# A change to a kernel

A Trainium2 kernel in raw Bass for eight cores. Each change is traced through the code before it is run; then its result is given, and at the end why.

## The inputs

From the reference program:

~~~python
D_MODEL = 1024
BATCH = 1
SEQ = 512
DEPTH = 2
N_HEADS = 16
D_NOPE = 64
D_V = 64
D_CQ = 256
D_CKV = 128
IDX_HEADS = 8
IDX_DIM = 64
TOPK_MAX = 256
Q_BLOCK = 128
W_IN_COLS = D_CQ + D_CKV + IDX_DIM + IDX_HEADS
CONV_WIDTH = 31
D_FF = 4 * D_MODEL
NUM_BUCKETS = 32
MAX_EXACT = 16
MAX_DISTANCE = 128
EPS = 1e-6
N_ATTN_LAYERS = (DEPTH + 1) // 2
N_CONV_LAYERS = DEPTH // 2
kernel_name = "dsa_conformer_interleaved_hybrid"
_drawn_inputs = setup_inputs
def setup_inputs(seed: int = 0) -> dict:
    key = jax.random.key(seed)
    ks = iter(jax.random.split(key, 32))
    nrm = lambda shape, scale: jax.random.normal(next(ks), shape, jnp.float32) * scale
    gain = lambda shape: 1.0 + 0.05 * jax.random.normal(next(ks), shape, jnp.float32)
    nA, nB, D = N_ATTN_LAYERS, N_CONV_LAYERS, D_MODEL
    return {
        "x": nrm((BATCH, SEQ, D), 1.0),
        "norm_mix": gain((DEPTH, D)),
        "norm_mlp": gain((DEPTH, D)),
        "norm_final": gain((D,)),
        "rel_bias": nrm((NUM_BUCKETS, N_HEADS), 0.5),
        "attn_w_in": nrm((nA, D, W_IN_COLS), D ** -0.5),
        "attn_q_norm": gain((nA, D_CQ)),
        "attn_kv_norm": gain((nA, D_CKV)),
        "attn_kidx_norm": gain((nA, IDX_DIM)),
        "attn_w_qidx": nrm((nA, D_CQ, IDX_HEADS * IDX_DIM), D_CQ ** -0.5),
        "attn_w_uq": nrm((nA, D_CQ, N_HEADS * D_NOPE), D_CQ ** -0.5),
        "attn_w_uk": nrm((nA, D_CKV, N_HEADS, D_NOPE), D_CKV ** -0.5),
        "attn_w_uv": nrm((nA, D_CKV, N_HEADS, D_V), D_CKV ** -0.5),
        "attn_w_o": nrm((nA, N_HEADS * D_V, D), (N_HEADS * D_V) ** -0.5),
        "conv_w_pw1": nrm((nB, D, 2 * D), D ** -0.5),
        "conv_b_pw1": nrm((nB, 2 * D), 0.02),
        "conv_w_dw": nrm((nB, CONV_WIDTH, D), CONV_WIDTH ** -0.5),
        "conv_b_dw": nrm((nB, D), 0.02),
        "conv_ln_g": gain((nB, D)),
        "conv_ln_b": nrm((nB, D), 0.02),
        "conv_w_pw2": nrm((nB, D, D), D ** -0.5),
        "conv_b_pw2": nrm((nB, D), 0.02),
        "mlp_w_up": nrm((DEPTH, D, D_FF), D ** -0.5),
        "mlp_w_down": nrm((DEPTH, D_FF, D), D_FF ** -0.5),
    }
def setup_inputs(seed=0):
    import zlib
    import numpy as np
    out = dict(_drawn_inputs(seed))
    spreads = {}
    factors = {'attn_kv_norm': 3.133,
     'conv_b_pw1': 6.557,
     'conv_b_dw': 3.889,
     'conv_ln_b': 7.811,
     'conv_b_pw2': 4.455,
     'conv_ln_g': 3.833}
    for name, (base, spread) in spreads.items():
        noise = np.random.default_rng([zlib.crc32(name.encode()), seed]).standard_normal(out[name].shape)
        drawn = base * np.exp(spread * noise) if base else spread * noise
        out[name] = __import__('jax').numpy.asarray(drawn.astype(out[name].dtype))
    for name, factor in factors.items():
        out[name] = (out[name] * factor).astype(out[name].dtype)
    return out
~~~

## The kernel

This version passes the check below. Parts that the changes do not touch are left out, as marked.

~~~python
from contextlib import ExitStack
import concourse.bass as bass
from concourse import mybir
from concourse.alu_op_type import AluOpType as ALU
F32 = mybir.dt.float32
ACT = mybir.ActivationFunctionType
AXIS = mybir.AxisListType
CORES = 8
P = 128
SEQ, D, D_FF = 512, 1024, 4096
KT = D // P
HEADS, D_HEAD = 16, 64
# ... lines 13 to 19 stand in the diff
EPS = 1e-6
MASKED, NOT_YET, TAKEN = -1e30, -3e38, -3.4e38
OWN = SEQ // CORES
HALO = 32
ROWS = OWN + HALO
KB = SEQ // P
NEAR = SEQ - ROWS - MAX_DISTANCE
BAND = SEQ - NEAR
REV = ROWS - 1 + BAND
X_PARTS = ((0, 1), (1, 2), (2, 4), (4, 6), (6, 7), (7, 8))
X_PART = tuple(i for i, (first, end) in enumerate(X_PARTS) for _ in range(first, end))
# ... lines 31 to 38 left out
RING, EARLY = 18, 10
def mlp_chunk(layer, kind, j):
    first = (C_MLP0, C_MLP1)[layer]
    if kind == "up":
        return first + (4 * j if j < 2 else 8 * j - 8)
    return first + min(8 * j + 12, 8 * GROUPS - 4 * (GROUPS - j))
V_MIX0, V_MLP0, V_MIX1, V_MLP1, V_QN, V_BDW, V_LNG, V_LNB, V_DW = 0, 8, 16, 24, 32, 34, 42, 50, 58
# ... lines 46 to 60 stand in the diff
    with ctx:
        def sb(name, shape, dt=F32):
            return ctx.enter_context(nc.sbuf_tensor(name, shape, dt))
        def sem(name):
            return ctx.enter_context(nc.semaphore(name))
        ring = sb("ring", [P, RING, CHUNK])
        attn_b = sb("attn_b", [P, 4096])
# ... lines 68 to 74 stand in the diff
        ps = ctx.enter_context(nc.psum_tensor("ps", [P, 8, 512], F32))
        def tiles(ap, n):
            return ap.rearrange("p (k n) -> p k n", n=n)
        attn_a = ring[:, EARLY:RING, :].rearrange("p c n -> p (c n)")
        band = tiles(attn_a[0:ROWS, 0:HEADS * BAND], BAND)
# ... lines 80 to 95 stand in the diff
        caus = sc[0:ROWS, 4608:5120]
        rows_rsum = tiles(sc[:, 512:704], ROWS)
        sqk, ssum = tiles(sc[:, 0:1024], SEQ), sc[:, 1024:1536]
        junk = sc[:, 2304:3328]
        relb, onehot, revs = sc[0:NB, 3328:3344], sc[0:NB, 3344:3344 + REV], sc[0:HEADS, 3840:3840 + REV]
# ... lines 101 to 108 left out
        uT, conv, dev, dsq = tiles(sc[:, 4096:4864], ROWS), sc[:, 0:512], sc[:, 512:1024], sc[:, 1024:1536]
        act_taps, tap_sums, products = ([t[:, 512 * i:512 * i + 512].rearrange("p (m j n) -> p m j n", m=2, n=OWN) for i in r]
                                        for t, r in ((attn_b, range(ACT_PLACES)), (attn_b, range(ACT_PLACES, ACT_PLACES + 2)),
                                                     (sa, range(2))))
        z, sz, squares = sc[:, 2560:3072], sc[:, 3072:3584], sc[:, 2560:3584]
# ... lines 114 to 121 stand in the diff
        rsum = tiles(sc[0:ROWS, 704:960], P)
        ms, rr = [small[0:ROWS, 120 + i:121 + i] for i in range(4)], [small[0:ROWS, 124 + i:125 + i] for i in range(4)]
# ... lines 124 to 144 stand in the diff
                "halo_mm", "chain", "glu_mm", "glu_own_rdy", "glu_halo_rdy", "gate_rdy", "u_rdy", "ut_mm", "tap", "mean_mm",
                "dev_rdy", "dsq_rdy", "var_mm", "z_rdy", "silu_rdy", "table_rdy", "act_taps_rdy",
                "conv_rdy", "val_mm", "val_rdy", "inv_rdy", "root_rdy", "ones_rdy", "y_rdy", "nfin_in",
                "batch_summed", "parts_rdy", "pick_rdy", "pick_mm", "rr2_rdy"))
        x_in = [sem(f"x_in{i}") for i in range(len(X_PARTS))]
        ring_in = [sem(f"ring_in{i}") for i in range(RING)]
        def col(v, k=0):
            return vec[:, v + k:v + k + 1]
# ... lines 153 to 165 left out
        def slot_free(sp, c):
            if c >= RING:
                sp.wait_ge(used, c - RING + 1)
            elif c >= EARLY + 6:
                sp.wait_ge(pv_mm, HEADS // 2)
# ... lines 171 to 189 stand in the diff
            sp.dma_start(rev_dram.ap(), revs).then_inc(rev_out, 16)
            sp.wait_ge(rev_out, 16)
            skewed = bass.AP(tensor=rev_dram, offset=0, ap=[[1, ROWS], [REV, HEADS], [1, BAND]])
            sp.dma_start(band[:, :, :], skewed).then_inc(band_in, 16)
            for c in range(CHUNKS):
                slot_free(sp, c)
                sp.dma_start(at(c), weights[c]).then_inc(ring_in[c % RING], 16)
                if c == C_MLP0 + 12:
                    sp.wait_ge(x_rdy, 2)
                    sp.dma_start(bp2, b_pw2).then_inc(bias_in, 16)
                    sp.dma_start(nfin, norm_final.to_broadcast([OWN, D])).then_inc(nfin_in, 16)
            sp.wait_ge(y_rdy, 2)
            sp.dma_start(out, y).then_inc(out_done, 16)
            sp.wait_ge(out_done, 16)
        @block.gpsimd
        def _(pool):
            pool.memset(ident[:, :], 0.0).then_inc(const_rdy, 1)
            pool.memset(ones[:, :], 1.0).then_inc(const_rdy, 1)
            pool.wait_ge(const_rdy, 2)
            pool.affine_select(out=ident[:, :], in_=ident[:, :], compare_op=ALU.not_equal, fill=1.0, base=0,
                               pattern=[[-1, P]], channel_multiplier=1).then_inc(const_rdy, 1)
            for k in range(KT):
                pool.wait_ge(sqk_rdy, k + 1)
                if k == 0:
                    pool.tensor_scalar(ssum, sqk[:, 0, :], 1.0, 1.0, ALU.mult, ALU.mult).then_inc(ssum_add, 1)
# ... lines 215 to 220 stand in the diff
                pool.tensor_tensor(lg[:, h, NEAR:SEQ], lg[:, h, NEAR:SEQ], band[:, h, :], ALU.add).then_inc(bias_added, 1)
        @block.scalar
        def _(act):
            roots = [0]
            def square_root(dst, src):
                roots[0] += 1
                act.wait_ge(inv_rdy, roots[0])
                act.activation(dst, src, ACT.Sqrt).then_inc(root_rdy, 1)
            act.dma_start(gain[:, :], first_gain).then_inc(gain_in, 16)
            act.dma_start(relb, rel_bias).then_inc(rel_in, 16)
            act.dma_start(onehot, buckets).then_inc(rel_in, 16)
            def load_table(function):
                tables[0] += 1
                act.activation(small[:, 231:232], ones[:, 0:1], function).then_inc(table_rdy, 1)
# ... lines 235 to 296 stand in the diff
                    act.activation(lg[:, t, :], lg[:, t, :], ACT.Exp, bias=nmax[:, t:t + 1],
                                   accum_out=sums[:, t:t + 1]).then_inc(ex_rdy, 1)
                h = t - 2
                if h >= 0:
# ... lines 301 to 303 left out
                    act.activation(pT[:, h % 4, :], ps[:, h % 2, 0:KB * ROWS], ACT.Copy).then_inc(pt_rdy, 1)
            def norm_stat(n, rows):
                act.wait_ge(x_rdy, 2 * n + 2)
                act.activation(squares[0:rows, :] if n else junk[0:rows, :], x[0:rows, :], ACT.Square, scale=D ** -0.5,
                               accum_out=ms[n][0:rows, :]).then_inc(ss_rdy, 1)
# ... lines 309 to 354 left out
            def multiply_taps(g, number):
# ... lines 356 to 358 left out
                for m in range(2):
                    for j in range(BATCH):
                        i = BATCH * number + j
                        last = act.activation(act_taps[batch % ACT_PLACES][:, m, j, :], uT[:, 2 * g + m, i:i + OWN], ACT.Identity,
                                              scale=col(V_DW, TAPS * (2 * g + m) + i), bias=0.0 if i else col(V_BDW, 2 * g + m))
# ... lines 364 to 388 left out
            for half in range(2):
                t = slice(512 * half, 512 * half + 512)
                act.wait_ge(x_rdy, 7 + half)
                act.activation(last_squares[:, half, :], x[0:OWN, t], ACT.Square, scale=D ** -0.5,
                               accum_out=ms3[half]).then_inc(ss_rdy, 1)
            square_root(root10[0:OWN, 0:1], inv10[0:OWN, 0:1])
            act.wait_ge(rr_rdy, 5)
            act.activation(y[:, 512:1024], y[:, 512:1024], ACT.Copy, scale=rr[3][0:OWN, :]).then_inc(y_rdy, 1)
        @block.vector
        def _(dve):
            links = [0]
            def link(ins):
                links[0] += 1
                ins.then_inc(chain, 1)
                dve.wait_ge(chain, links[0])
            roots = [0]
            def inverse_root(dst, v, i, y, t):
                roots[0] += 1
                dve.reciprocal(i, v).then_inc(inv_rdy, 1)
                dve.wait_ge(root_rdy, roots[0])
                link(dve.tensor_tensor(t, y, y, ALU.mult))
                link(dve.tensor_tensor(t, t, v, ALU.mult))
                link(dve.tensor_scalar(t, t, -0.5, 1.5, ALU.mult, ALU.add))
                return dve.tensor_tensor(dst, y, t, ALU.mult)
            def row_inverse_root(dst, mean_square, rows):
# ... lines 414 to 422 stand in the diff
                pick_rdy, 1)
            dve.tensor_copy(tiles(pick[OWN:ROWS, :], HALO),
# ... lines 425 to 470 stand in the diff
                dve.match_replace(score, m8, score, TAKEN).then_inc(taken, 1)
                dve.wait_ge(taken, 2 * r + 2)
            dve.tensor_scalar(score, score, TAKEN, MASKED, ALU.not_equal, ALU.mult).then_inc(mask_rdy, 1)
            dve.wait_ge(mask_rdy, 1)
            dve.tensor_tensor(score, score, caus, ALU.add).then_inc(mask_rdy, 1)
            dve.wait_ge(mask_rdy, 2)
            for t in range(HEADS + 4):
                if t < HEADS:
# ... lines 479 to 482 left out
                    dve.tensor_scalar(nmax[:, t:t + 1], rmax[:, t:t + 1], -1.0, None, ALU.mult).then_inc(nm_rdy, 1)
# ... lines 484 to 558 left out
            def multiply(g, number):
                dst = products[number % 2] if number else tap_sums[g % 2]
                i = VECTOR_BATCHES[number]
                dve.tensor_tensor(dst[:, :, 0:min(BATCH, TAPS - i), :], *windows(g, i), ALU.mult).then_inc(tap, 1)
            def add(g, number, after):
# ... lines 564 to 622 left out
            for half in range(2):
                t = slice(512 * half, 512 * half + 512)
                dve.scalar_tensor_tensor(x[0:OWN, t], own_half(half), rr[2][0:OWN, :], x[0:OWN, t], ALU.mult,
                                         ALU.add).then_inc(x_rdy, 1)
            dve.wait_ge(nfin_in, 16)
            for half in range(2):
                t = slice(512 * half, 512 * half + 512)
                dve.wait_ge(x_rdy, 7 + half)
                last = dve.tensor_tensor(y[:, t], x[0:OWN, t], nfin[:, t], ALU.mult)
# ... lines 632 to 636 left out
            dve.tensor_scalar(y[:, 0:512], y[:, 0:512], rr[3][0:OWN, :], None, ALU.mult).then_inc(y_rdy, 1)
        @block.tensor
        def _(pe):
            def keep_clock(pause, bank):
                for _ in range(PAUSES[pause]):
# ... lines 642 to 678 stand in the diff
                                         stop=k == 1)
# ... lines 680 to 726 stand in the diff
            def values(pair):
                pe.wait_ge(pt_rdy, 2 * pair + 2)
                if pair >= 2:
                    pe.wait_ge(o_rdy, pair - 1)
# ... lines 731 to 737 left out
            def inverse_sums(pair):
# ... lines 739 to 741 left out
                pe.transpose(ps[:, 4 + pair % 2, 0:ROWS], rsum[:, pair % 2, :], ident[0:ROWS, 0:ROWS]).then_inc(ot_mm, 1)
# ... lines 743 to 753 left out
            def out_rows(pair, rows):
                w, first, last = tiles(at(C_WO + pair // 2), D)[:, pair % 2, :], pair == 0, pair == KT - 1
# ... lines 756 to 831 left out
            def mlp(layer):
# ... lines 833 to 853 left out
                def own_side(j, f):
                    first = P * (f % 4) + OWN * (f // 4)
                    return hid_own[j % 2][:, first:first + OWN]
                def halo_side(j, f):
                    first = P * (f % 2) + HALO * (f // 2)
# ... lines 859 to 908 left out
            def by_channel(g):
# ... lines 910 to 913 left out
                dst = values_and_gates(g)
# ... lines 915 to 969 left out
def kernel(**inputs):
# ... lines 971 to 976 left out
    def by_partition(w):
        return _np.ascontiguousarray(w.reshape(-1, P, w.shape[-1]).transpose(1, 0, 2))
# ... lines 979 to 993 left out
    def cols(v):
        return v.reshape(-1, P).T
    w_in = a["attn_w_in"][0]
    c_q, c_kv, k_idx, w_idx = _np.split(w_in, [D_CQ, D_CQ + D_CKV, D_CQ + D_CKV + IDX_DIM], axis=1)
    vectors = [cols(a["norm_mix"][0]), cols(a["norm_mlp"][0]), cols(a["norm_mix"][1]), cols(a["norm_mlp"][1]),
# ... lines 999 to 1002 left out
    near = NB // 2
    large = near + (_np.log(_np.maximum(dist, 1).astype(_np.float32) / near) / _np.float32(_math.log(MAX_DISTANCE / near))
                    * (NB - near)).astype(_np.int32)
    bucket = _np.where(dist < near, dist, _np.minimum(large, NB - 1))
# ... lines 1007 to 1019 stand in the diff
    for core in range(CORES):
        newest = OWN * core + OWN - 1
        keys = _np.zeros((SEQ, D), _np.float32)
        keys[SEQ - 1 - newest:] = xs[:newest + 1]
        own = _np.ascontiguousarray(keys[::-1][:ROWS])
# ... lines 1025 to 1035 stand in the diff
    program(nc, *args)
    r = _run(nc, maps, core_ids=list(range(CORES)))
    return _np.concatenate([r.results[c]["out"][::-1] for c in range(CORES)])[None]
~~~

## The check

Each version is built for the chip and then run in the instruction-level simulator with its race detector on. The run must end, and the outputs must be finite and agree with the reference within bounds. A version can fail by a data race, a semaphore race, a deadlock, NaN or inf, wrong values, a read of memory that it has not written, or a refusal by the build. The simulator fills memory that was never written with NaN and refuses most reads of bytes that still belong to an earlier tile.

## Change 1, to the kernel above

~~~diff
--- before.py
+++ after.py
@@ -13,7 +13,9 @@
 D_CQ, D_CKV = 256, 128
 IDX_HEADS, IDX_DIM = 8, 64
 W_IN = D_CQ + D_CKV + IDX_DIM + IDX_HEADS
-KV_COLS, OWN_COLS = D_CKV + IDX_DIM, D_CQ + IDX_HEADS
+KW_COLS = IDX_DIM + IDX_HEADS
+Q_COLS = KW_COLS + D_CQ
+G_QN, G_KIN, G_COLS = KT, KT + 2, KT + 3
 TOPK = min(256, SEQ // 4)
 NB, MAX_DISTANCE = 32, 128
 TAPS = 31
@@ -46,15 +48,17 @@
 V_KVN = V_DW + KT * TAPS
 V_KIN, V_PW1 = V_KVN + 1, V_KVN + 2
 V_HALO, V_ALL = V_PW1 + 2 * KT, V_PW1 + 2 * KT + 1
+SCORE_BANKS, LATENT_BANKS = (6, 7, 0, 1), (1, 0, 4, 3)
+VALUE_ORDER = tuple((kb, part) for part in range(2) for kb in range(KB))
 UNITS, BATCH, ACT_BATCHES, ACT_PLACES = 4, 4, 3, 6
 ACT_TAPS = BATCH * ACT_BATCHES
 VECTOR_BATCHES = tuple(range(ACT_TAPS, TAPS, BATCH))
 V_STEPS = 2 * len(VECTOR_BATCHES) - 1
 HALF = KT // 2
-PAUSES = {"first inputs": 8, "projection norms": 9, "key latents": 4, "index queries": 2, "exponentials": 8,
+PAUSES = {"first inputs": 8, "exponentials": 8,
           "first probabilities": 3, "deviations": 5, "gated rows": 14, "second pointwise sums": 8,
           "attention's sums": 6, "first MLP's sums": 4}
-def program(nc, keys_t, own_x, causal, first_gain, vectors, w_in, rel_bias, buckets, w_qidx, w_uq, w_uk, w_uv,
+def program(nc, first_in, own_x, causal, first_gain, vectors, rel_bias, buckets, w_qidx, w_uq, w_uk, w_uv,
             b_pw2, norm_final, weights, out):
     rev_dram = nc.dram_tensor("reversed_bias", (HEADS, REV), F32, kind="Internal")
     ctx = ExitStack()
@@ -68,7 +72,7 @@
         sa = sb("sa", [P, 4096])
         sc = sb("sc", [P, 5120])
         x = sb("x", [ROWS, D])
-        vec, gain = sb("vec", [P, V_ALL]), sb("gain", [P, KT])
+        vec, gain = sb("vec", [P, V_ALL]), sb("gain", [P, G_COLS])
         ident = sb("ident", [P, P])
         ones = sb("ones", [P, P])
         pick, small = sb("pick", [ROWS, P]), sb("small", [P, 240])
@@ -80,16 +84,17 @@
         ckv = tiles(attn_a[:, 3584:4096], P)
         lg = tiles(attn_a[0:ROWS, 4096:4096 + HEADS * SEQ], SEQ)
         val = tiles(attn_a[:, 12288:16384], HEADS * D_HEAD)
-        xkT, win = tiles(attn_a[:, 4096:8192], SEQ), tiles(attn_a[:, 8192:8192 + KT * W_IN], W_IN)
+        xin = tiles(attn_a[:, 4096:4096 + KT * (SEQ + W_IN)], SEQ + W_IN)
+        xkT, win = xin[:, :, 0:SEQ], xin[:, :, SEQ:SEQ + W_IN]
         wqidx, wuq = tiles(attn_a[:, 12288:13312], 512), tiles(attn_a[:, 13312:15360], 1024)
-        xoT = tiles(attn_a[:, 15360:15360 + KT * ROWS], ROWS)
         def own_keys(k):
             last = xkT[:, k, SEQ - 1:SEQ]
             return bass.AP(tensor=last.tensor, offset=last.offset, ap=[last.ap[0], [-1, ROWS]])
         wuk, wuv = tiles(attn_b[:, 0:1024], P), attn_b[:, 1024:2048]
         qlT, ckvT = tiles(attn_b[:, 2048:3584], ROWS), attn_b[:, 3584:4096]
         qiT, qhT, cqT = tiles(sa[:, 0:384], ROWS), tiles(sa[:, 384:1152], ROWS), tiles(sa[:, 1152:1344], ROWS)
-        cq, kid, kidT = sa[0:ROWS, 1344:1600], tiles(sa[:, 1600:2112], P), sa[:, 2112:2624]
+        wT, ksq, kidT = sa[IDX_DIM:KW_COLS, 1344:1344 + ROWS], sa[0:IDX_DIM, 1600:2112], sa[:, 2112:2624]
+        cqsq, rdiag, kvsq = sc[:, 1728:1920], tiles(attn_b[:, 2048:2560], P), tiles(attn_b[:, 2560:3072], P)
         relu_s = tiles(sa[0:ROWS, 2624:3648], SEQ)
         score = sc[0:ROWS, 0:512]
         pT, oT = tiles(sc[:, 1536:3072], KB * ROWS), tiles(sc[:, 3840:4608], ROWS)
@@ -114,8 +119,9 @@
         x3g = tiles(sc[:, 1536:2048], OWN)
         last_squares = tiles(sc[0:OWN, 0:1024], 512)
         y = sc[0:OWN, 3584:4608]
-        v5, ms9, v10, r10 = small[:, 0:5], small[:, 5:14], small[:, 14:24], small[:, 24:34]
-        sso = small[0:ROWS, 34:35]
+        ss5, ms5, v5, r5, y5, t5 = (small[:, 5 * i:5 * i + 5] for i in range(6))
+        ksum, v4, r4, y4, t4 = (small[:, 128 + 4 * i:132 + 4 * i] for i in range(5))
+        exponent, v10 = small[:, 32:37], small[:, 148:149]
         wsc = small[0:ROWS, 40:48]
         m8 = small[0:ROWS, 48:56]
         rmax, nmax, sums = (small[0:ROWS, 56 + 16 * i:72 + 16 * i] for i in range(3))
@@ -124,21 +130,23 @@
         ms3 = [small[0:OWN, 222 + i:223 + i] for i in range(2)]
         mean, rr2, rr_parts = small[:, 128:192], small[:, 232:234], small[0:ROWS, 234:236]
         inv, root, step = (sc[:, 1536 + OWN * i:1536 + OWN * i + OWN] for i in range(3))
-        inv10, root10, step10 = (small[:, 192 + 10 * i:202 + 10 * i] for i in range(3))
+        inv10, root10, step10 = (small[:, 192 + i:193 + i] for i in range(3))
         variance, rstd = sc[:, 1728:1792], sc[:, 4608:4672]
-        (vec_in, gain_in, own_rdy, xo_in, rel_in, caus_in, wq_in, wu_in, rev_out, band_in, bias_in, out_done, const_rdy,
-         win_rdy, sqk_rdy, ssum_add, ss_mm, rev_mm, rev_rdy, kv_mm, own_mm, stat_rdy, own_stat, ckv_rdy,
-         kid_rdy, cq_rdy, kT_mm, kT_rdy, cqT_mm, cqT_rdy, qi_mm, qi_rdy, qh_mm, qh_rdy, sc_mm, sc_relu, sc_acc, taken,
+        (vec_in, gain_in, xo_in, rel_in, caus_in, wq_in, wuq_in, wu_in, rev_out, band_in, bias_in, out_done, const_rdy,
+         win_rdy, ckvw_rdy, sqk_rdy, ssum_add, rev_mm, rev_rdy, cq_mm, kid_mm, kid_rdy, wT_rdy, wsc_mm, wsc_rdy, ksq_rdy, ksum_mm,
+         ksum_rdy, step4, r4_rdy, rdiag_rdy, scale_mm, scaled, cqsq_rdy, cqsum_mm, ckv_mm, stat_rdy, step5, r5_rdy, ckv_rdy,
+         kT_mm, kT_rdy, cqT_rdy, qi_mm, qi0_rdy, qi_rdy, qh_mm, qh_rdy, sc_mm, sc_relu, sc_acc, taken,
          mask_rdy, ql_mm, ql_rdy, lg_mm, lg_rdy, bias_added, lgd_rdy, nm_rdy, ex_rdy, rc_rdy, pt_mm, pt_rdy, pv_mm,
          o_rdy, ot_mm, rt_rdy, x_rdy, ss_rdy, rr_rdy, used, xt_mm, xg_rdy, relu_rdy, hid_rdy, ht_mm,
          halo_mm, chain, glu_mm, glu_own_rdy, glu_halo_rdy, gate_rdy, u_rdy, ut_mm, tap, mean_mm, dev_rdy, dsq_rdy,
          var_mm, z_rdy, silu_rdy, table_rdy, act_taps_rdy, conv_rdy, val_mm, val_rdy, inv_rdy, root_rdy,
          ones_rdy, y_rdy, nfin_in, batch_summed, parts_rdy, pick_rdy, pick_mm, rr2_rdy) = (
             sem(name) for name in (
-                "vec_in", "gain_in", "own_rdy", "xo_in", "rel_in", "caus_in", "wq_in", "wu_in", "rev_out", "band_in", "bias_in",
-                "out_done", "const_rdy", "win_rdy", "sqk_rdy", "ssum_add", "ss_mm", "rev_mm", "rev_rdy",
-                "kv_mm", "own_mm", "stat_rdy", "own_stat", "ckv_rdy", "kid_rdy", "cq_rdy", "kT_mm", "kT_rdy",
-                "cqT_mm", "cqT_rdy", "qi_mm", "qi_rdy", "qh_mm", "qh_rdy", "sc_mm", "sc_relu", "sc_acc", "taken",
+                "vec_in", "gain_in", "xo_in", "rel_in", "caus_in", "wq_in", "wuq_in", "wu_in", "rev_out", "band_in", "bias_in",
+                "out_done", "const_rdy", "win_rdy", "ckvw_rdy", "sqk_rdy", "ssum_add", "rev_mm", "rev_rdy", "cq_mm", "kid_mm",
+                "kid_rdy", "wT_rdy", "wsc_mm", "wsc_rdy", "ksq_rdy", "ksum_mm", "ksum_rdy", "step4", "r4_rdy", "rdiag_rdy",
+                "scale_mm", "scaled", "cqsq_rdy", "cqsum_mm", "ckv_mm", "stat_rdy", "step5", "r5_rdy", "ckv_rdy",
+                "kT_mm", "kT_rdy", "cqT_rdy", "qi_mm", "qi0_rdy", "qi_rdy", "qh_mm", "qh_rdy", "sc_mm", "sc_relu", "sc_acc", "taken",
                 "mask_rdy", "ql_mm", "ql_rdy", "lg_mm", "lg_rdy", "bias_added", "lgd_rdy", "nm_rdy", "ex_rdy",
                 "rc_rdy", "pt_mm", "pt_rdy", "pv_mm", "o_rdy", "ot_mm", "rt_rdy", "x_rdy", "ss_rdy", "rr_rdy",
                 "used", "xt_mm", "xg_rdy", "relu_rdy", "hid_rdy", "ht_mm",
@@ -171,19 +179,18 @@
             elif c >= EARLY + 2:
                 sp.wait_ge(pt_mm, 4 * (c - EARLY - 1))
             elif c >= EARLY:
-                sp.wait_ge(kT_mm, 2)
+                sp.wait_ge(kT_mm, 1)
                 sp.wait_ge(bias_added, HEADS)
         block = ctx.enter_context(nc.Block())
         @block.sync
         def _(sp):
             for i, (first, end) in enumerate(X_PARTS):
-                sp.dma_start(xkT[:, first:end, :], keys_t[:, first:end, :]).then_inc(x_in[i], 16)
-                sp.dma_start(win[:, first:end, :], w_in[:, first:end, :]).then_inc(x_in[i], 16)
+                sp.dma_start(xin[:, first:end, :], first_in[:, first:end, :]).then_inc(x_in[i], 16)
+            sp.dma_start(wqidx[:, :, :], w_qidx).then_inc(wq_in, 16)
+            sp.dma_start(wuq[:, :, :], w_uq).then_inc(wuq_in, 16)
             sp.dma_start(vec[:, :], vectors).then_inc(vec_in, 16)
+            sp.dma_start(caus, causal).then_inc(caus_in, 16)
             sp.dma_start(x[:, :], own_x).then_inc(xo_in, 16)
-            sp.dma_start(wqidx[:, :, :], w_qidx).then_inc(wq_in, 16)
-            sp.dma_start(wuq[:, :, :], w_uq).then_inc(wu_in, 16)
-            sp.dma_start(caus, causal).then_inc(caus_in, 16)
             sp.dma_start(wuk[:, :, :], w_uk).then_inc(wu_in, 16)
             sp.dma_start(wuv, w_uv).then_inc(wu_in, 16)
             sp.wait_ge(rev_rdy, 1)
@@ -215,6 +222,30 @@
                 else:
                     pool.wait_ge(ssum_add, k)
                     pool.tensor_tensor(ssum, ssum, sqk[:, k % 2, :], ALU.add).then_inc(ssum_add, 1)
+            def inverse_root(dst, v, y, t, steps):
+                def link(ins):
+                    steps[1] += 1
+                    ins.then_inc(steps[0], 1)
+                    pool.wait_ge(steps[0], steps[1])
+                link(pool.tensor_tensor(y, v, exponent[:, 0:v.shape[1]], ALU.pow))
+                link(pool.tensor_tensor(t, y, y, ALU.mult))
+                link(pool.tensor_tensor(t, t, v, ALU.mult))
+                link(pool.tensor_scalar(t, t, -0.5, 1.5, ALU.mult, ALU.add))
+                return pool.tensor_tensor(dst, y, t, ALU.mult)
+            pool.memset(exponent, -0.5).then_inc(step5, 1)
+            pool.wait_ge(step5, 1)
+            pool.wait_ge(ksum_rdy, 2)
+            pool.tensor_scalar(v4, ss5[:, 0:4], EPS, EPS * EPS, ALU.mult, ALU.add).then_inc(step4, 1)
+            pool.wait_ge(step4, 1)
+            pool.tensor_tensor(v4, v4, ksum, ALU.add).then_inc(step4, 1)
+            pool.wait_ge(step4, 2)
+            inverse_root(r4, v4, y4, t4, [step4, 2]).then_inc(r4_rdy, 1)
+            pool.wait_ge(stat_rdy, KB + 2)
+            pool.tensor_scalar(v5, ss5, EPS, EPS * EPS, ALU.mult, ALU.add).then_inc(step5, 1)
+            pool.wait_ge(step5, 2)
+            pool.tensor_tensor(v5, v5, ms5, ALU.add).then_inc(step5, 1)
+            pool.wait_ge(step5, 3)
+            inverse_root(r5, v5, y5, t5, [step5, 3]).then_inc(r5_rdy, 1)
             pool.wait_ge(band_in, 16)
             for h in range(HEADS):
                 pool.wait_ge(lg_rdy, h + 1)
@@ -235,62 +266,81 @@
                 act.wait_ge(table_rdy, tables[0])
             tables = [0]
             act.wait_ge(const_rdy, 2)
-            load_table(ACT.Sqrt)
+            load_table(ACT.Exp)
             for k in range(KT):
-                act.wait_ge(x_in[X_PART[k]], 32)
+                act.wait_ge(x_in[X_PART[k]], 16)
                 if k >= 2:
                     act.wait_ge(ssum_add, k - 1)
                 act.activation(sqk[:, k % 2, :], xkT[:, k, :], ACT.Square, scale=D ** -0.5).then_inc(sqk_rdy, 1)
-                act.activation(xoT[:, k, :], own_keys(k), ACT.Copy).then_inc(own_rdy, 1)
-            act.wait_ge(xo_in, 16)
-            act.activation(junk[0:ROWS, :], x[:, :], ACT.Square, scale=D ** -0.5, accum_out=sso).then_inc(own_stat, 1)
-            for b in range(KB):
-                act.wait_ge(kv_mm, b + 1)
-                act.activation(sa[:, 2624 + 192 * b:2752 + 192 * b], ps[:, b, 0:D_CKV], ACT.Square, scale=D_CKV ** -0.5,
-                               accum_out=ms9[:, b:b + 1]).then_inc(stat_rdy, 1)
-                act.activation(sa[:, 2752 + 192 * b:2816 + 192 * b], ps[:, b, D_CKV:KV_COLS], ACT.Square, scale=IDX_DIM ** -0.5,
-                               accum_out=ms9[:, 4 + b:5 + b]).then_inc(stat_rdy, 1)
-            act.wait_ge(own_mm, 1)
-            act.wait_ge(ones_rdy, 2)
-            act.activation(sc[0:ROWS, 1728:1984], ps[0:ROWS, 4, 0:D_CQ], ACT.Square, scale=D_CQ ** -0.5,
-                           accum_out=ms9[0:ROWS, 8:9]).then_inc(own_stat, 1)
-            square_root(root10, inv10)
-            act.wait_ge(cq_rdy, 2)
-            for b in range(KB):
-                act.activation(ckv[:, b, :], ps[:, b, 0:D_CKV], ACT.Copy, scale=r10[:, b:b + 1]).then_inc(ckv_rdy, 1)
-            act.wait_ge(kT_mm, 1)
-            act.activation(ckvT, ps[:, 6, :], ACT.Copy, scale=col(V_KVN)).then_inc(kT_rdy, 1)
-            act.wait_ge(qi_mm, 1)
-            act.activation(qiT.rearrange("p k n -> p (k n)"), ps[:, 4, 0:4 * ROWS], ACT.Copy).then_inc(qi_rdy, 1)
-            def queries(n):
-                act.wait_ge(qh_mm, n + 1)
-                act.activation(qhT[:, 4 * n:4 * n + 4, :].rearrange("p k n -> p (k n)"), ps[:, 1 + n, 0:4 * ROWS], ACT.Copy,
-                               scale=D_HEAD ** -0.5).then_inc(qh_rdy, 1)
+            act.wait_ge(gain_in, 16)
+            act.wait_ge(cq_mm, 1)
+            for n in range(2):
+                act.activation(cqT[:, n, :], ps[:, 2 + n, 0:ROWS], ACT.Copy, scale=gain[:, G_QN + n:G_QN + n + 1]).then_inc(
+                    cqT_rdy, 1)
+            act.wait_ge(kid_mm, 2)
+            for half in range(2):
+                act.activation(kidT[IDX_DIM * half:IDX_DIM * half + IDX_DIM, 256:512], ps[0:IDX_DIM, 1, 0:256], ACT.Copy).then_inc(
+                    kid_rdy, 1)
+            newest = ps[IDX_DIM:KW_COLS, 1, 255:256]
+            act.activation(wT, bass.AP(tensor=newest.tensor, offset=newest.offset, ap=[newest.ap[0], [-1, ROWS]]), ACT.Copy).then_inc(
+                wT_rdy, 1)
+            act.wait_ge(qi_mm, 2)
+            act.activation(qiT[:, 1:4, :].rearrange("p k n -> p (k n)"), ps[:, 4, 0:3 * ROWS], ACT.Copy,
+                           scale=gain[:, G_KIN:G_KIN + 1]).then_inc(qi_rdy, 1)
+            act.wait_ge(kid_rdy, 4)
+            act.activation(ksq, kidT[0:IDX_DIM, :], ACT.Square, scale=IDX_DIM ** -0.5).then_inc(ksq_rdy, 1)
             for h in range(IDX_HEADS):
                 act.wait_ge(sc_mm, h + 1)
                 if h >= 2:
                     act.wait_ge(sc_acc, h - 1)
-                act.activation(relu_s[:, h % 2, :], ps[0:ROWS, 3 + h % 2, :], ACT.Relu).then_inc(sc_relu, 1)
+                act.activation(relu_s[:, h % 2, :], ps[0:ROWS, SCORE_BANKS[h % 4], :], ACT.Relu).then_inc(sc_relu, 1)
+                if h == 1:
+                    act.wait_ge(ksum_mm, 1)
+                    act.activation(ss5[:, 0:4], ps[:, 2, 208:212], ACT.Copy).then_inc(ksum_rdy, 1)
+                    act.activation(ksum, ps[:, 2, 212:216], ACT.Copy).then_inc(ksum_rdy, 1)
+                if h == 4:
+                    act.wait_ge(r4_rdy, 1)
+                    for b in range(KB):
+                        act.activation(rdiag[:, b, :], ident[:, :], ACT.Copy, scale=r4[:, b:b + 1]).then_inc(rdiag_rdy, 1)
+            act.activation(tiles(cqsq, ROWS), ps[:, 2:4, 0:ROWS], ACT.Square, scale=D_CQ ** -0.5).then_inc(cqsq_rdy, 1)
+            act.wait_ge(ones_rdy, 2)
+            act.wait_ge(xo_in, 16)
+            act.activation(junk[0:ROWS, :], x[:, :], ACT.Square, scale=D ** -0.5, accum_out=ss5[0:ROWS, 4:5]).then_inc(stat_rdy, 1)
+            act.wait_ge(cqsum_mm, 1)
+            act.activation(ms5[0:ROWS, 4:5], ps[0:ROWS, 2, 216:217], ACT.Copy).then_inc(stat_rdy, 1)
+            act.wait_ge(ckv_mm, 1)
+            for b in range(KB):
+                act.activation(kvsq[:, b, :], ps[:, 5, P * b:P * b + P], ACT.Square, scale=D_CKV ** -0.5,
+                               accum_out=ms5[:, b:b + 1]).then_inc(stat_rdy, 1)
+            def queries(n):
+                act.wait_ge(qh_mm, n + 1)
+                act.activation(qhT[:, 4 * n:4 * n + 4, :].rearrange("p k n -> p (k n)"), ps[:, 4 - n, 0:4 * ROWS], ACT.Copy,
+                               scale=D_HEAD ** -0.5).then_inc(qh_rdy, 1)
             queries(0)
             queries(1)
-            def take_values(*parts):
-                for n in parts:
-                    act.wait_ge(val_mm, n + 1)
-                    act.activation(val[:, n // 2, 512 * (n % 2):512 * (n % 2) + 512], ps[:, 3 - n % 2, :],
-                                   ACT.Copy).then_inc(val_rdy, 1)
-            take_values(0, 1)
             latents = qlT.rearrange("p (g m e) n -> p g e m n", m=4, e=2)
+            act.wait_ge(r5_rdy, 1)
+            for b in range(KB):
+                act.activation(ckv[:, b, :], ps[:, 5, P * b:P * b + P], ACT.Copy, scale=r5[:, b:b + 1]).then_inc(ckv_rdy, 1)
             for n in range(4):
                 act.wait_ge(ql_mm, n + 1)
-                act.activation(latents[:, n % 2, n // 2], tiles(ps[:, (1, 4, 5, 0)[n], 0:4 * ROWS], ROWS),
+                act.activation(latents[:, n % 2, n // 2], tiles(ps[:, LATENT_BANKS[n], 0:4 * ROWS], ROWS),
                                ACT.Copy).then_inc(ql_rdy, 1)
-            take_values(2, 3)
-            load_table(ACT.Exp)
+            act.wait_ge(kT_mm, 1)
+            act.wait_ge(vec_in, 16)
+            act.activation(ckvT, ps[:, 7, :], ACT.Copy, scale=col(V_KVN)).then_inc(kT_rdy, 1)
+            def take_values(first):
+                for i in range(first, first + KB):
+                    kb, part = VALUE_ORDER[i]
+                    act.wait_ge(val_mm, i + 1)
+                    act.activation(val[:, kb, 512 * part:512 * part + 512], ps[:, 2 + i % 2, :], ACT.Copy).then_inc(val_rdy, 1)
             for h in range(HEADS):
+                if h == HEADS // 2:
+                    take_values(0)
                 if h == HEADS - 4:
-                    take_values(*range(4, 2 * KB))
+                    take_values(KB)
                 act.wait_ge(lg_mm, h + 1)
-                act.activation(lg[:, h, :], ps[0:ROWS, 6 + h % 2, :], ACT.Copy).then_inc(lg_rdy, 1)
+                act.activation(lg[:, h, :], ps[0:ROWS, 6 + h % 2, :], ACT.Copy, scale=r5[0:ROWS, 4:5]).then_inc(lg_rdy, 1)
             for t in range(HEADS + 2):
                 if t < HEADS:
                     act.wait_ge(nm_rdy, t + 1)
@@ -414,9 +464,8 @@
                 v = v10[0:rows, 0:1]
                 link(dve.tensor_scalar(v, mean_square, EPS, None, ALU.add))
                 return inverse_root(dst, v, inv10[0:rows, 0:1], root10[0:rows, 0:1], step10[0:rows, 0:1])
-            dve.memset(v10[:, 9:10], 1.0).then_inc(ones_rdy, 1)
-            dve.memset(ms9[:, 8:9], 1.0).then_inc(ones_rdy, 1)
-            dve.memset(v5[:, 4:5], 1.0).then_inc(ones_rdy, 1)
+            dve.memset(ss5[:, 4:5], 1.0).then_inc(ones_rdy, 1)
+            dve.memset(ms5[:, 4:5], 1.0).then_inc(ones_rdy, 1)
             dve.memset(rr_parts, 0.0).then_inc(parts_rdy, 1)
             dve.wait_ge(const_rdy, 3)
             dve.tensor_copy(tiles(pick[0:OWN, :], OWN), ident[0:OWN, 0:OWN].unsqueeze(1).to_broadcast([OWN, 2, OWN])).then_inc(
@@ -425,46 +474,36 @@
                             ident[OWN:ROWS, OWN:ROWS].unsqueeze(1).to_broadcast([HALO, 4, HALO])).then_inc(pick_rdy, 1)
             dve.wait_ge(gain_in, 16)
             for k in range(KT):
-                dve.wait_ge(x_in[X_PART[k]], 32)
-                dve.tensor_scalar(win[:, k, :], win[:, k, :], gain[:, k:k + 1], None, ALU.mult).then_inc(win_rdy, 1)
-            dve.wait_ge(own_stat, 1)
-            dve.wait_ge(ones_rdy, 3)
-            dve.tensor_scalar(v10[0:ROWS, 9:10], sso, EPS, None, ALU.add)
-            dve.tensor_scalar(v5[0:ROWS, 4:5], sso, EPS, None, ALU.add)
-            dve.wait_ge(ss_mm, 1)
-            link(dve.tensor_scalar(v5[:, 0:4], ps[:, 5, 0:4], EPS, None, ALU.add))
-            dve.wait_ge(stat_rdy, 2 * KB)
-            dve.wait_ge(own_stat, 2)
-            for t, v in ((slice(0, 4), slice(0, 4)), (slice(4, 9), slice(0, 5))):
-                last = dve.scalar_tensor_tensor(v10[:, t], v5[:, v], EPS, ms9[:, t], ALU.mult, ALU.add)
-            link(last)
-            link(inverse_root(r10, v10, inv10, root10, step10))
-            own_scaled = [dve.tensor_scalar(cq, ps[0:ROWS, 4, 0:D_CQ], r10[0:ROWS, 8:9], None, ALU.mult),
-                          dve.tensor_scalar(wsc, ps[0:ROWS, 4, D_CQ:OWN_COLS], r10[0:ROWS, 9:10], (IDX_HEADS * IDX_DIM) ** -0.5,
-                                            ALU.mult, ALU.mult)]
-            for ins in own_scaled:
-                ins.then_inc(cq_rdy, 1)
-            dve.wait_ge(rev_mm, 1)
-            dve.tensor_copy(revs, ps[0:HEADS, 7, 0:REV]).then_inc(rev_rdy, 1)
-            dve.wait_ge(cqT_mm, 1)
-            for n in range(2):
-                dve.tensor_scalar(cqT[:, n, :], ps[:, 5, 128 * n:128 * n + ROWS], col(V_QN, n), None, ALU.mult).then_inc(
-                    cqT_rdy, 1)
-            for b in range(KB):
-                dve.wait_ge(ckv_rdy, b + 1)
-                dve.tensor_scalar(tiles(kid[:, b, :], IDX_DIM), ps[:, b, D_CKV:KV_COLS].unsqueeze(1).to_broadcast([P, 2, IDX_DIM]),
-                                  r10[:, 4 + b:5 + b], None, ALU.mult).then_inc(kid_rdy, 1)
-            dve.wait_ge(kT_mm, 2)
-            dve.tensor_scalar(kidT, ps[:, 7, :], col(V_KIN), None, ALU.mult).then_inc(kT_rdy, 1)
-            dve.wait_ge(caus_in, 16)
-            dve.wait_ge(cq_rdy, 2)
+                dve.wait_ge(x_in[X_PART[k]], 16)
+                for part, done in ((slice(0, Q_COLS), win_rdy), (slice(Q_COLS, W_IN), ckvw_rdy)):
+                    dve.tensor_scalar(win[:, k, part], win[:, k, part], gain[:, k:k + 1], None, ALU.mult).then_inc(done, 1)
+                if k == 1:
+                    dve.wait_ge(rev_mm, 1)
+                    dve.tensor_copy(revs, ps[0:HEADS, 7, 0:REV]).then_inc(rev_rdy, 1)
+            dve.wait_ge(kid_mm, 1)
+            for half in range(2):
+                dve.tensor_copy(kidT[IDX_DIM * half:IDX_DIM * half + IDX_DIM, 0:256], ps[0:IDX_DIM, 0, 0:256]).then_inc(kid_rdy, 1)
+            dve.wait_ge(qi_mm, 1)
+            dve.tensor_scalar(qiT[:, 0, :], ps[:, 5, 0:ROWS], gain[:, G_KIN:G_KIN + 1], None, ALU.mult).then_inc(qi0_rdy, 1)
+            dve.wait_ge(wsc_mm, 1)
+            dve.tensor_scalar(wsc, ps[0:ROWS, 2, 200:208], (IDX_HEADS * IDX_DIM) ** -0.5, None, ALU.mult).then_inc(wsc_rdy, 1)
+            dve.wait_ge(wsc_rdy, 1)
+            dve.wait_ge(ssum_add, KT)
             for h in range(IDX_HEADS):
                 dve.wait_ge(sc_relu, h + 1)
-                if h:
+                if h == 0:
+                    ins = dve.tensor_scalar(score, relu_s[:, 0, :], wsc[:, 0:1], None, ALU.mult)
+                else:
                     dve.wait_ge(sc_acc, h)
-                dve.scalar_tensor_tensor(score, relu_s[:, h % 2, :], wsc[:, h:h + 1], score if h else caus, ALU.mult,
-                                         ALU.add).then_inc(sc_acc, 1)
+                    ins = dve.scalar_tensor_tensor(score, relu_s[:, h % 2, :], wsc[:, h:h + 1], score, ALU.mult, ALU.add)
+                ins.then_inc(sc_acc, 1)
+            dve.wait_ge(scale_mm, 1)
             dve.wait_ge(sc_acc, IDX_HEADS)
+            dve.tensor_tensor(score, score, ps[0:ROWS, 6, :], ALU.mult).then_inc(scaled, 1)
+            dve.wait_ge(caus_in, 16)
+            dve.wait_ge(scaled, 1)
+            dve.tensor_tensor(score, score, caus, ALU.add).then_inc(scaled, 1)
+            dve.wait_ge(scaled, 2)
             for r in range(TOPK // 8):
                 dve.max(m8, score).then_inc(taken, 1)
                 dve.wait_ge(taken, 2 * r + 1)
@@ -642,37 +681,26 @@
                     pe.matmul(ps[:, bank, 0:P], ones[:, :], ones[:, :], start=True, stop=True)
             pe.wait_ge(const_rdy, 3)
             keep_clock("first inputs", 6)
-            for k in range(KT + 1):
-                if k < KT:
-                    pe.wait_ge(win_rdy, k + 1)
-                    for b in range(KB):
-                        last = pe.matmul(ps[:, b, 0:KV_COLS], xkT[:, k, P * b:P * b + P], win[:, k, 0:KV_COLS], start=k == 0,
-                                         stop=k == KT - 1)
-                        if k == KT - 1:
-                            last.then_inc(kv_mm, 1)
-                if k:
-                    pe.wait_ge(own_rdy, k)
-                    last = pe.matmul(ps[0:ROWS, 4, 0:OWN_COLS], xoT[:, k - 1, :], win[:, k - 1, KV_COLS:W_IN], start=k == 1,
-                                     stop=k == KT)
-            last.then_inc(own_mm, 1)
-            pe.wait_ge(rel_in, 32)
-            pe.matmul(ps[0:HEADS, 7, 0:REV], relb, onehot, start=True, stop=True).then_inc(rev_mm, 1)
-            pe.wait_ge(ssum_add, KT)
-            for b in range(KB):
-                last = pe.matmul(ps[:, 5, b:b + 1], ssum[:, P * b:P * b + P], ones[:, 0:1], start=True, stop=True)
-            last.then_inc(ss_mm, 1)
-            keep_clock("projection norms", 6)
-            pe.wait_ge(cq_rdy, 2)
-            for n in range(2):
-                last = pe.transpose(ps[:, 5, 128 * n:128 * n + ROWS], cq[:, 128 * n:128 * n + 128], ident[0:ROWS, 0:ROWS])
-            last.then_inc(cqT_mm, 1)
-            keep_clock("key latents", 6)
-            pe.wait_ge(ckv_rdy, KB)
-            for b in range(KB):
-                last = pe.transpose(ps[:, 6, P * b:P * b + P], ckv[:, b, :], ident[:, :])
-            last.then_inc(kT_mm, 1)
-            def feature_tiles(bank, w, first):
-                for t in range(4):
+            def latent_keys(b, k):
+                return pe.matmul(ps[:, 5, P * b:P * b + P], xkT[:, k, P * b:P * b + P], win[:, k, Q_COLS:W_IN], start=k == 0,
+                                 stop=k == KT - 1)
+            for k in range(KT):
+                pe.wait_ge(win_rdy, k + 1)
+                for n in range(2):
+                    last = pe.matmul(ps[:, 2 + n, 0:ROWS], win[:, k, KW_COLS + P * n:KW_COLS + P * n + P],
+                                     own_keys(k), start=k == 0, stop=k == KT - 1)
+                if k == KT - 1:
+                    last.then_inc(cq_mm, 1)
+                for half in range(2):
+                    last = pe.matmul(ps[0:KW_COLS, half, 0:256], win[:, k, 0:KW_COLS], xkT[:, k, 256 * half:256 * half + 256],
+                                     start=k == 0, stop=k == KT - 1)
+                    if k == KT - 1:
+                        last.then_inc(kid_mm, 1)
+                if k == 0:
+                    pe.wait_ge(rel_in, 32)
+                    pe.matmul(ps[0:HEADS, 7, 0:REV], relb, onehot, start=True, stop=True).then_inc(rev_mm, 1)
+            def feature_tiles(bank, w, first, n):
+                for t in range(n):
                     f = slice(P * (first + t), P * (first + t) + P)
                     for k in range(2):
                         last = pe.matmul(ps[:, bank, ROWS * t:ROWS * t + ROWS], w[:, k, f], cqT[:, k, :], start=k == 0,
@@ -680,47 +708,77 @@
                 return last
             pe.wait_ge(wq_in, 16)
             pe.wait_ge(cqT_rdy, 2)
-            feature_tiles(4, wqidx, 0).then_inc(qi_mm, 1)
+            feature_tiles(5, wqidx, 0, 1).then_inc(qi_mm, 1)
+            feature_tiles(4, wqidx, 1, 3).then_inc(qi_mm, 1)
+            pe.wait_ge(wT_rdy, 1)
+            pe.transpose(ps[0:ROWS, 2, 200:208], wT, ident[IDX_DIM:KW_COLS, IDX_DIM:KW_COLS]).then_inc(wsc_mm, 1)
+            pe.wait_ge(kid_rdy, 4)
+            for h in range(IDX_HEADS):
+                half = slice(IDX_DIM * (h % 2), IDX_DIM * (h % 2) + IDX_DIM)
+                if h == 0:
+                    pe.wait_ge(qi0_rdy, 1)
+                if h == 2:
+                    pe.wait_ge(qi_rdy, 1)
+                if h >= 4:
+                    pe.wait_ge(sc_relu, h - 3)
+                pe.matmul(ps[0:ROWS, SCORE_BANKS[h % 4], :], qiT[half, h // 2, :], kidT[half, :], start=True, stop=True).then_inc(
+                    sc_mm, 1)
+                if h == 3:
+                    pe.wait_ge(ksq_rdy, 1)
+                    pe.wait_ge(ssum_add, KT)
+                    pe.wait_ge(wsc_rdy, 1)
+                    for b in range(KB):
+                        pe.matmul(ps[:, 2, 208 + b:209 + b], ssum[:, P * b:P * b + P], ones[:, 0:1], start=True, stop=True)
+                        last = pe.matmul(ps[:, 2, 212 + b:213 + b], ksq[:, P * b:P * b + P], ones[0:IDX_DIM, 0:1], start=True,
+                                         stop=True)
+                    last.then_inc(ksum_mm, 1)
+            pe.wait_ge(ckvw_rdy, KT)
             pe.wait_ge(rev_rdy, 1)
-            pe.wait_ge(kid_rdy, KB)
             for b in range(KB):
-                last = pe.transpose(ps[:, 7, P * b:P * b + P], kid[:, b, :], ident[:, :])
-            last.then_inc(kT_mm, 1)
-            pe.wait_ge(qi_rdy, 1)
-            keep_clock("index queries", 0)
-            pe.wait_ge(kT_rdy, 2)
-            for h in range(IDX_HEADS):
-                half = slice(64 * (h % 2), 64 * (h % 2) + 64)
-                if h >= 2:
-                    pe.wait_ge(sc_relu, h - 1)
-                pe.matmul(ps[0:ROWS, 3 + h % 2, :], qiT[half, h // 2, :], kidT[half, :], start=True, stop=True).then_inc(
-                    sc_mm, 1)
-            pe.wait_ge(wu_in, 48)
-            feature_tiles(1, wuq, 0).then_inc(qh_mm, 1)
-            feature_tiles(2, wuq, 4).then_inc(qh_mm, 1)
-            def key_values(*parts):
-                for n in parts:
-                    if n == 0:
-                        pe.wait_ge(sc_relu, IDX_HEADS)
-                    elif n == 1:
-                        pe.wait_ge(qh_rdy, 2)
-                    else:
-                        pe.wait_ge(val_rdy, n - 1)
-                    pe.matmul(ps[:, 3 - n % 2, :], ckvT[:, P * (n // 2):P * (n // 2) + P],
-                              wuv[:, 512 * (n % 2):512 * (n % 2) + 512], start=True, stop=True).then_inc(val_mm, 1)
-            key_values(0, 1)
+                for k in range(KT):
+                    last = latent_keys(b, k)
+                if b == 0:
+                    pe.wait_ge(sc_relu, 5)
+                    for part in range(KB):
+                        pe.wait_ge(rdiag_rdy, part + 1)
+                        r = pe.matmul(ps[0:ROWS, 6, P * part:P * part + P], ones[:, 0:ROWS], rdiag[:, part, :], start=True, stop=True)
+                    r.then_inc(scale_mm, 1)
+            last.then_inc(ckv_mm, 1)
+            pe.wait_ge(cqsq_rdy, 1)
+            for n in range(2):
+                last = pe.matmul(ps[0:ROWS, 2, 216:217], cqsq[:, ROWS * n:ROWS * n + ROWS], ones[:, 0:1], start=n == 0, stop=n == 1)
+            last.then_inc(cqsum_mm, 1)
+            pe.wait_ge(wuq_in, 16)
+            feature_tiles(4, wuq, 0, 4).then_inc(qh_mm, 1)
+            pe.wait_ge(sc_relu, IDX_HEADS)
+            feature_tiles(3, wuq, 4, 4).then_inc(qh_mm, 1)
+            pe.wait_ge(wu_in, 32)
             pe.wait_ge(qh_rdy, 2)
             for n in range(4):
                 half = slice(64 * (n // 2), 64 * (n // 2) + 64)
                 for t in range(4):
-                    last = pe.matmul(ps[:, (1, 4, 5, 0)[n], ROWS * t:ROWS * t + ROWS], wuk[half, 4 * (n % 2) + t, :],
+                    last = pe.matmul(ps[:, LATENT_BANKS[n], ROWS * t:ROWS * t + ROWS], wuk[half, 4 * (n % 2) + t, :],
                                      qhT[half, 4 * (n % 2) + t, :], start=True, stop=True)
                 last.then_inc(ql_mm, 1)
-            key_values(2, 3)
+            pe.wait_ge(ckv_rdy, KB)
+            for b in range(KB):
+                last = pe.transpose(ps[:, 7, P * b:P * b + P], ckv[:, b, :], ident[:, :])
+            last.then_inc(kT_mm, 1)
+            def key_values(first):
+                for i in range(first, first + KB):
+                    kb, part = VALUE_ORDER[i]
+                    if i >= 2:
+                        pe.wait_ge(val_rdy, i - 1)
+                    pe.matmul(ps[:, 2 + i % 2, :], ckvT[:, P * kb:P * kb + P], wuv[:, 512 * part:512 * part + 512], start=True,
+                              stop=True).then_inc(val_mm, 1)
+            pe.wait_ge(kT_rdy, 1)
             pe.wait_ge(ql_rdy, 4)
+            pe.wait_ge(scaled, 1)
             for h in range(HEADS):
+                if h == HEADS // 2:
+                    key_values(0)
                 if h == HEADS - 4:
-                    key_values(*range(4, 2 * KB))
+                    key_values(KB)
                 if h >= 2:
                     pe.wait_ge(lg_rdy, h - 1)
                 pe.matmul(ps[0:ROWS, 6 + h % 2, :], qlT[:, h, :], ckvT, start=True, stop=True).then_inc(lg_mm, 1)
@@ -1007,13 +1065,14 @@
     buckets = (bucket[None, :] == _np.arange(NB)[:, None]).astype(_np.float32)
     buckets[NB - 1] -= 1.0
     shared = {
-        "first_gain": cols(a["norm_mix"][0]).copy(),
-        "w_in": by_partition(_np.concatenate([c_kv, k_idx, c_q, w_idx], axis=1)),
+        "first_gain": _np.ascontiguousarray(_np.concatenate(
+            [cols(a["norm_mix"][0]), cols(a["attn_q_norm"][0]), _np.concatenate([a["attn_kidx_norm"][0]] * 2)[:, None]], axis=1)),
         "rel_bias": _np.ascontiguousarray(a["rel_bias"]), "buckets": buckets,
         "w_qidx": by_partition(a["attn_w_qidx"][0]), "w_uq": by_partition(a["attn_w_uq"][0]),
         "w_uk": by_partition(a["attn_w_uk"][0].transpose(1, 2, 0).reshape(HEADS * D_HEAD, D_CKV)),
         "w_uv": _np.ascontiguousarray(a["attn_w_uv"][0].reshape(D_CKV, HEADS * D_HEAD)),
         "b_pw2": _np.ascontiguousarray(a["conv_b_pw2"]), "norm_final": a["norm_final"].reshape(1, D), "weights": weights}
+    first_weights = by_partition(_np.concatenate([k_idx, w_idx, c_q, c_kv], axis=1))
     xs = a["x"][0]
     rows, slots = _np.arange(ROWS), _np.arange(SEQ)
     maps = []
@@ -1025,11 +1084,11 @@
         token = newest - SEQ + 1 + slots
         visible = (slots[None, :] <= SEQ - 1 - rows[:, None]) & (token[None, :] >= 0)
         halo = _np.full((P, 1), 1.0 if core else 0.0, _np.float32)
-        maps.append({"keys_t": by_partition(keys.T), "own_x": own,
+        maps.append({"first_in": _np.ascontiguousarray(_np.concatenate([by_partition(keys.T), first_weights], axis=2)), "own_x": own,
                      "causal": _np.where(visible, 0.0, NOT_YET).astype(_np.float32),
                      "vectors": _np.ascontiguousarray(_np.concatenate(vectors + [halo], axis=1)), **shared})
     nc = _bacc.Bacc("TRN2", target_bir_lowering=False, num_devices=1)
-    names = ("keys_t", "own_x", "causal", "first_gain", "vectors", "w_in", "rel_bias", "buckets", "w_qidx", "w_uq",
+    names = ("first_in", "own_x", "causal", "first_gain", "vectors", "rel_bias", "buckets", "w_qidx", "w_uq",
              "w_uk", "w_uv", "b_pw2", "norm_final", "weights")
     args = [nc.dram_tensor(n, maps[0][n].shape, _mybir.dt.float32, kind="ExternalInput").ap() for n in names]
     args.append(nc.dram_tensor("out", (OWN, D), _mybir.dt.float32, kind="ExternalOutput").ap())
~~~

### Trace

1. Hunks in order.
   - Constants: `KW_COLS`=72, `Q_COLS`=328, `G_COLS`=11; new bank tables; `PAUSES` loses three keys.
   - Buffers: `gain` [P,11]; `xin` replaces `xkT`/`win`; `xoT` goes; `wT`, `ksq`, `cqsq`, `rdiag`, `kvsq` and new `small` columns arrive; `inv10`/`root10`/`step10` have one column.
   - Semaphores: both lists rewritten.
   - SP: first DMAs merged, reordered; `kT_mm` wait 1.
   - Pool: `exponent`, `r4`, `r5` by `ALU.pow`.
   - ACT: copies and squares rewritten; row scale moves to `lg`.
   - DVE: in-place `win` scaling, `kidT`, `wsc`, scores, scaling by bank 6.
   - PE: projections transposed, new bank order, values at heads 8 and 12.
   - Host: input packing.

2. Layout. `xin` covers 4096 to 4096+8*968=11840, below `wqidx` at 12288. Host: `by_partition(keys.T)` [128,8,512] beside 456 weight columns gives 968. Order is k_idx 0:64, w_idx 64:72, c_q 72:328, c_kv 328:456, which matches `KW_COLS` and `Q_COLS`. `first_gain` is 8+2+1=11 columns. The tuple and string lists run in the same order.

3. Does PE read `xkT` unordered, since it never waits on `x_in`? DVE waits `x_in[X_PART[k]], 16` on the one DMA that now carries both parts, then increments `win_rdy`. PE waits `win_rdy, k + 1`, so it is covered. `own_keys` is now a moving operand with step -1 along the free dimension; partitions stay in dim 0.

4. Bank 7 at the start: `rev_mm` is written in PE's k=0 pass, and DVE copies it out after k=1's scaling. Score h=1 writes bank 7 before PE reaches `wait_ge(rev_rdy, 1)`. Is that a race? PE has waited `win_rdy` 8, whose increments for k=2..7 follow the copy on DVE; the Trainium skill's PSUM page states the VectorE queue is strict FIFO. Covered. No cycle: PE's k=0 needs only `win_rdy` 1 and `rel_in`.

5. Bank 2 holds cq 0:96, wsc 200:208, sums 208:216 and 216. The cq group ends at k=7. ACT copies it, then writes `wT`; PE's transpose waits `wT_rdy`. DVE reads 200:208 and raises `wsc_rdy`; PE waits it before the sums. ACT reads the sums after `ksum_mm`. `cqsq` re-reads 0:96 after the head loop, and the next write waits `cqsq_rdy`. Later `start=True` matmuls in this bank clear bits rather than data, as the Trainium skill's PSUM page states, so cq survives.

6. `wT` reads `ps[64:72, 1, 255]` with step -1 for 96 columns: half 1 column 255 is slot 511, so it runs newest first, as the own rows do. The transpose uses lhsT [8,96] and `ident[64:72,64:72]`, giving [96,8]. Matches `wsc`.

7. Score loop.
   - Banks are 6,7,0,1. h=2 and h=3 reuse the kid banks, after `kid_rdy` 4 (two DVE, two ACT, full total) and `wT_rdy`.
   - h=4 waits `sc_relu` 1, h=7 waits 4.
   - After h=3 PE waits `ksq_rdy`, `ssum_add` 8 and `wsc_rdy`, none depending on later PE work.
   - ACT h=1 waits `ksum_mm`, which PE issues after h=3 without needing any `sc_relu`.
   - ACT h=4 waits `r4_rdy`; Pool needs `ksum_rdy` 2, raised at h=1. No cycle.

8. Does `score` overwrite live `sqk`? DVE waits `ssum_add, KT`, so Pool has read every square.

9. Scale matmul into bank 6: PE waits `sc_relu` 5 (h=4 was its last user) and each `rdiag_rdy`. `ones[:, 0:96]` against the diagonal broadcasts r4 by key. DVE multiplies one SBUF and one PSUM input, legal. Logit h=0 in bank 6 waits `scaled, 1`.

10. Pool counts: `step5` is 1 after the memset, then 2, 3, and links 4..7; `step4` 1, 2, then 3..6. `stat_rdy` totals 1+1+4=6=`KB + 2`. Rows 96:128 of column 4 come from the DVE memsets, ordered by ACT's `ones_rdy, 2` and then `stat_rdy`. Pool touches only SBUF. For `pow` on this engine the Trainium skill does not say; the operands have equal shapes.

11. Arithmetic. Let raw have mean square m and x have mean square s. Two norms give raw/sqrt(m+EPS*(s+EPS)); the code forms EPS*s+EPS²+m. The positive key factor passes through Relu; the query's positive row factor cannot change top-k order, and scores serve selection only. The index gain moves to the query features, duplicated for two heads. Padded zero keys give v=1e-12 and r=1e6, finite, times 0. Logits take `r5[0:ROWS,4:5]` before Pool adds the bias. `cqsq` reads ungained PSUM, as needed.

12. Later banks. Bank 5: qi tile 0 is read by DVE (`qi0_rdy`, waited at h=0) before `latent_keys`; each b group completes before the next. Bank 4: `qi_rdy` was waited at h=2 before wuq. Bank 3: `cqsq_rdy` was waited. Latents in 1,0,4,3 follow `sc_relu` 8 and `qh_rdy` 2. Bank 7 transposes follow `sc_relu` 8; logit h=1 waits `kT_rdy`. Values in 2/3 follow `ql_rdy` 4 and `kT_rdy`.

13. Values at h=8: ACT finishes `lg` 0..7 before `take_values(0)`; PE issued 0..7 before `key_values(0)`. i=2 waits `val_rdy` 1. At h=12, i=4 waits `val_rdy` 3. Both sides match, so no hang.

14. SBUF overlaps. `qlT` over `rdiag`/`kvsq`: ACT writes after `ql_mm`, behind PE's scale matmul, and after `r5_rdy`. `lg` over `xin`: after `lg_mm`. `val` over `wuq`: after `val_mm`. Ring slots 10 and 11 hold `band` and `ckv`; `kT_mm` 1 is now the only transpose group and suffices. `v10` at 148 lies inside `mean` (128:192), while `r4` etc. are dead by then; the conv lines using `mean` are left out, but the row norms ahead of the conv precede it by data flow and the later ones follow it.

15. Removed waits: ACT's `xo_in` stays; `vec_in` is now waited explicitly before `col(V_KVN)`. Square-root counts drop on ACT and DVE together, one each. `ident` for `rdiag` is ordered through `sc_mm`, behind PE's `const_rdy, 3`.

16. No fault found. Riskiest new access is score h=1 into bank 7, closed by `pe.wait_ge(win_rdy, k + 1)` at k=7; some doubt remains over Pool `pow` and reversed operands. Forecast: it passes.

Verdict before the run: it passes the check (chance of passing: 84 in 100).

### Result

The version passed the check. It also gave the right result on a Trainium2 chip.

## Why change 1 passed

A near version failed with a data race:

~~~text
RaceCondition: Single-core race (core 0)
WRITE(sc) without proper synchronization with prior op READ(sc) which is Pool instruction #15, but this WRITE is only synchronized with Pool instructions through #14.
Prior Instruction I-254 :  PL TensorTensor wait:S[ssum_add]>=6 out=[dt.float32@sc_set+1024:[[5120, 128], [1, 512]]] in=[dt.float32@sc_set+1024:[[5120, 128], [1, 512]], dt.float32@sc_set:[[5120, 128], [1, 512]]] op=AluOpType.add  update:S[ssum_add]++1
[cut]
~~~

From that version to this one:

~~~diff
--- before.py
+++ after.py
@@ -489,4 +489,5 @@
             dve.tensor_scalar(wsc, ps[0:ROWS, 2, 200:208], (IDX_HEADS * IDX_DIM) ** -0.5, None, ALU.mult).then_inc(wsc_rdy, 1)
             dve.wait_ge(wsc_rdy, 1)
+            dve.wait_ge(ssum_add, KT)
             for h in range(IDX_HEADS):
                 dve.wait_ge(sc_relu, h + 1)
~~~

The place that breaks without the added line is the first write of `score`. `score` is `sc[0:ROWS, 0:512]`, and `sqk[:, 0, :]` occupies the same first 512 columns of `sc`. The old code ordered them through `ss_mm`: PE waited `ssum_add, KT` and DVE waited `ss_mm`. That chain is gone, and the new PE wait on `ssum_add, KT` stands after h=3, too late for DVE's h=0.

Without the added line, DVE reaches h=0 through `sc_relu` 1. ACT's square at k=7 waited only `ssum_add, k - 1`, that is 6, which covers Pool's steps k=0..5 (the step at k=0 is a `tensor_scalar`, the others are adds). The add at k=6 is the last reader of slot 0, and nothing orders it.

The message names that read: a Pool TensorTensor waiting `ssum_add>=6`, input at `sc` offset 0, width 512, one Pool instruction past the synchronized one (#15 against #14). The writer is cut from the message, but in the printed code the next write to those columns is DVE's `dve.tensor_scalar(score, relu_s[:, 0, :], ...)`, and the added wait stands on DVE directly before that loop. `dve.wait_ge(ssum_add, KT)` is the only differing line and closes it. The deciding rule, that a write needs a wait covering the earlier read on another engine, comes from the message; the overlap comes from the code.

The trace in hindsight. Step 8 decided it, with the overlap and `ssum_add, KT` both right. Step 15 lists removed waits but omits the removed `ss_mm` chain that guarded `score` before, and step 16 names bank 7 instead as the riskiest access. Step 4's "needs only `win_rdy` 1 and `rel_in`" is short: PE's `const_rdy, 3` precedes that pass. No other number changes on recount. Step 14's slots 10 and 11 depend on `CHUNK`, and its `mean` claim on conv code, both left out. The build and the chip result settle the doubts on Pool `pow` and reversed operands for this kernel.

To carry over. When a change removes a wait chain and a later engine reuses a scratch buffer, find the last reader of those exact columns and count which of its increments the remaining waits really cover.
